# A change to a kernel

A Trainium2 kernel in Tile. Each change is traced through the code before it is run; then its result is given, and at the end why.

## The inputs

From the reference program:

~~~python
D_MODEL = 1024
BATCH = 1
SEQ = 1024
DEPTH = 1
CHUNK = 64
Q_BLOCK = 128
NORM_EPS = 1e-6
MLA_HEADS = 8
MLA_Q_RANK = 384
MLA_KV_RANK = 256
MLA_NOPE = 64
MLA_ROPE = 32
MLA_QK_DIM = MLA_NOPE + MLA_ROPE
MLA_V = 64
ROPE_THETA = 10000.0
FOX_HEADS = 8
FOX_HEAD_DIM = 64
FOX_WIDTH = FOX_HEADS * FOX_HEAD_DIM
SSM_HEADS = 16
SSM_HEAD_DIM = 64
SSM_INNER = SSM_HEADS * SSM_HEAD_DIM
SSM_GROUPS = 2
SSM_STATE = 128
SSM_CONV = 4
SSM_XBC = SSM_INNER + 2 * SSM_GROUPS * SSM_STATE
D_FF = 2816
FFN_CONV = 3
N_BRANCH = 3
MLA_OUT = MLA_HEADS * MLA_V
MLA_IN = MLA_Q_RANK + MLA_KV_RANK + MLA_ROPE
FOX_IN = 3 * FOX_WIDTH + FOX_HEADS
SSM_IN = SSM_INNER + SSM_XBC + SSM_HEADS
GATE_IN = N_BRANCH * D_MODEL
D_IN = MLA_IN + FOX_IN + SSM_IN + GATE_IN
kernel_name = "hybrid_mla_fox_ssd_gated_block"
~~~

The reference program's inputs, by name, type and shape:

~~~text
x: float32 [1, 1024, 1024]
positions: int32 [1, 1024]
norm_mix_g: float32 [1, 1024]
w_in: float32 [1, 1024, 7864]
b_gate: float32 [1, 3072]
mla_q_norm_g: float32 [1, 384]
mla_w_uq: float32 [1, 384, 768]
mla_kv_norm_g: float32 [1, 256]
mla_w_ukv: float32 [1, 256, 1024]
mla_q_gain: float32 [1, 96]
mla_k_gain: float32 [1, 96]
fox_q_gain: float32 [1, 64]
fox_k_gain: float32 [1, 64]
fox_b_f: float32 [1, 8]
ssm_conv_w: float32 [1, 4, 1536]
ssm_conv_b: float32 [1, 1536]
ssm_dt_bias: float32 [1, 16]
ssm_A_log: float32 [1, 16]
ssm_D: float32 [1, 16]
ssm_norm_g: float32 [1, 1024]
w_br_mla: float32 [1, 512, 1024]
w_br_fox: float32 [1, 512, 1024]
w_br_ssm: float32 [1, 1024, 1024]
w_out: float32 [1, 1024, 1024]
norm_ffn_g: float32 [1, 1024]
ffn_w_up: float32 [1, 1024, 5632]
ffn_conv_w: float32 [1, 3, 5632]
ffn_conv_b: float32 [1, 5632]
ffn_w_down: float32 [1, 2816, 1024]
~~~

## The kernel

This version passes the check below. Parts that the changes do not touch are left out, as marked.

~~~python
import math
from contextlib import ExitStack
import numpy as np
import concourse.bass as bass
import concourse.tile as tile
from concourse import mybir
from concourse.masks import make_identity
from concourse._compat import with_exitstack
F32 = mybir.dt.float32
F32R = mybir.dt.float32r
BF16 = mybir.dt.bfloat16
I32 = mybir.dt.int32
# ... lines 13 to 15 left out
PSUM = bass.MemoryType.PSUM
DRAM = bass.MemoryType.DRAM
P = 128
D = 1024
S = 1024
NT = S // P
NK = D // P
# ... lines 23 to 29 left out
NFH = NFF // 2
def f32(ap):
    return ap.bitcast(F32)
@with_exitstack
def block_kernel(ctx: ExitStack, tc: tile.TileContext, x, positions, norm_mix_g, w_in, b_gate,
# ... lines 35 to 39 left out
    V, A, G, T, SY = nc.vector, nc.scalar, nc.gpsimd, nc.tensor, nc.sync
    def TP(name, bufs, **kw):
        if kw.get("space") != DRAM:
            kw["reuse_waits"] = "tile"
        return tc.tile_pool(name=name, bufs=bufs, **kw)
# ... lines 45 to 53 left out
    def scratch(shape, name, dt=F32):
        return dp.tile(shape, dt, name=name, tag=name)
# ... lines 56 to 62 left out
    g_d = [scratch([NK, P, S], f"g_d{b}") for b in range(3)]
    att_d = [scratch([512, S], f"att_d{b}") for b in range(2)]
    cum_d = scratch([2, P, P], "cum_d")
    ys_d = scratch([NK, P, S], "ys_d")
# ... lines 67 to 80 left out
    G.affine_select(out=tri, in_=ones, compare_op=ALU.is_ge, fill=0.0, base=0,
                    pattern=[[1, P]], channel_multiplier=-1)
    strict = const([P, P], F32, "strict")
    G.affine_select(out=strict, in_=ones, compare_op=ALU.is_gt, fill=0.0, base=0,
                    pattern=[[-1, P]], channel_multiplier=1)
    mssd = const([P, 4, P], BF16, "mssd")
    G.memset(mssd, 0.0)
    G.affine_select(out=mssd, in_=mssd, compare_op=ALU.is_ge, fill=NEG, base=0,
                    pattern=[[0, 4], [1, P]], channel_multiplier=-1)
    mfox = const([P, P], BF16, "mfox")
    G.memset(mfox, 0.0)
    G.affine_select(out=mfox, in_=mfox, compare_op=ALU.is_ge, fill=NEG, base=0,
                    pattern=[[-1, P]], channel_multiplier=1)
# ... lines 94 to 96 left out
    def bcast(src, n, name, pool=None):
# ... lines 98 to 103 left out
    pc_n = const([P, NK], F32, "pc_n")
# ... lines 105 to 109 left out
    def uid(s):
        cnt[0] += 1
        return f"{s}_{cnt[0]}"
    def split(h, l, src, he=None, le=None):
        he = he or A
        le = le or V
        i = A.activation(h, src, AF.Copy) if he is A else he.tensor_copy(h, src)
        return i, le.tensor_sub(l, src, f32(h))
    def rsqrt(pool, y, v, n):
        yi = pool.tile([P, n], I32, name=uid("rs_i"), tag="rs_i")
        V.tensor_single_scalar(yi, v.bitcast(I32), 1, op=ALU.logical_shift_right)
# ... lines 121 to 123 left out
        for _ in range(3):
# ... lines 125 to 131 left out
    def mm3(ps, lh, ll, rh, rl, nk):
        n = 3 * nk
        i = 0
        for k in range(nk):
            for a, b in ((lh, rh), (lh, rl), (ll, rh)):
                T.matmul(ps, a(k), b(k), start=(i == 0), stop=(i == n - 1))
                i += 1
# ... lines 139 to 142 left out
    def norm_tile(pool, tag, spool, psp, xt, gbc, h, l, t, ptag):
# ... lines 144 to 149 left out
        A.activation(xn, xt, AF.Square, accum_out=ss)
# ... lines 151 to 158 left out
        half, c0 = t // 4, (t % 4) * P
        for g in range(2):
            pt = psp.tile([P, 4, P], F32, name=uid("pt"), tag=ptag, bufs=2)
# ... lines 162 to 164 left out
            hs = h[half][:, 4 * g:4 * g + 4, c0:c0 + P]
# ... lines 166 to 169 left out
    def tok(hl, t):
        half, c0 = t // 4, (t % 4) * P
# ... lines 172 to 175 left out
    psp = pjp.enter_context(TP("psb", 1, space=PSUM))
    def acc(name="acc", tag="mm"):
        return psp.tile([P, 512], F32, name=uid(name), tag=tag, bufs=4 if tag == "mm" else 2)
    def tps(shape=None):
        return psp.tile(shape or [P, 4, P], F32, name=uid("tp"), tag="tp", bufs=2)
# ... lines 181 to 234 left out
        V.scalar_tensor_tensor(out=ra, in0=rc, scalar=-1.0, in1=rc, op0=ALU.mult, op1=ALU.max)
# ... lines 236 to 238 left out
        A.activation(cos, ra, AF.Sin, bias=hpi, scale=-1.0)
# ... lines 240 to 244 left out
        pt = psp.tile([P, 84], F32, name="pcp", tag="tp", bufs=2)
        T.transpose(pt, pr, ident[0:84, 0:84])
        A.activation(pc_g, pt, AF.Copy, scale=0.5)
# ... lines 248 to 257 left out
        pt = psp.tile([P, NK], F32, name="pcn", tag="tp", bufs=2)
        T.transpose(pt, pr, ident[0:NK, 0:NK])
        A.activation(pc_n, pt, AF.Copy)
        for col, src, sc in ((gq_col, mla_q_gain, 96.0 ** -0.5), (gk_col, mla_k_gain, 1.0)):
# ... lines 262 to 265 left out
        for col, src, sc in ((fq_col, fox_q_gain, 0.125), (fk_col, fox_k_gain, 1.0)):
# ... lines 267 to 292 left out
                raw = mp.tile([P, 1, 512], F32, name=uid("raw"), tag="raw", bufs=3)[:, 0, :]
# ... lines 294 to 303 left out
        def load_cols(k0, k1, c0=0, c1=672):
# ... lines 305 to 307 left out
                raw = mp.tile([P, 1, 672], F32, name=uid("raw"), tag="sq", bufs=1)
            else:
                raw = mp.tile([P, 1, 512], F32, name=uid("raw"), tag="raw", bufs=3)[:, :, 0:c1 - c0]
# ... lines 311 to 383 left out
            raw = fvp.tile([P, 2, 256], F32, name=uid("raw"), tag="vr", bufs=2)
# ... lines 385 to 397 left out
                raw = zrp.tile([P, 2, 512], F32, name=uid("raw"), tag="zr", bufs=4)
            else:
                raw = f32(fpl.tile([P, 2, 512], F32R, name=uid("raw"), tag=("wh", "wl")[k // 2 % 2]))
            SY.dma_start(raw, w_inv[:, k:k + 2, c0:c0 + 512])
            raws.append((k, raw))
    def heads_turn(t, qn, kn):
        for src, col, dsts in ((qn, gq_col, (q_h, q_l)), (kn, gk_col, (k_h, k_l))):
            for g in range(2):
# ... lines 406 to 409 left out
                sl = mp.tile([96, 4, P], F32R, name=uid("sl"), tag="sl")
# ... lines 411 to 415 left out
    with ExitStack() as pm:
# ... lines 417 to 431 left out
        for t in range(NT):
# ... lines 433 to 443 left out
            for i in range(2):
# ... lines 445 to 449 left out
                hs = slice(4 * i, 4 * i + 4)
# ... lines 451 to 492 left out
        k, raw = raws.pop(0)
# ... lines 494 to 499 left out
    for _ in range(NK // 2):
# ... lines 501 to 503 left out
    fpl = pfl.enter_context(TP("fill", 2, side="right"))
# ... lines 505 to 513 left out
    def ft(n, shape=(P, NT, 24), d=F32):
        return fp.tile(list(shape), d, name=n, tag=n)
# ... lines 516 to 520 left out
        V.scalar_tensor_tensor(out=yn, in0=yv, scalar=-1.0, in1=yv, op0=ALU.mult, op1=ALU.min)
# ... lines 522 to 531 left out
        V.scalar_tensor_tensor(out=q_, in0=q_, scalar=1.0, in1=s_, op0=ALU.add, op1=ALU.mult)
        V.tensor_scalar_max(mn[:, :, 8:24], yv[:, :, 8:24], 0.0)
        V.scalar_tensor_tensor(out=dt, in0=q_[:, :, 8:24], scalar=2.0, in1=mn[:, :, 8:24],
                               op0=ALU.mult, op1=ALU.add)
        V.tensor_scalar_min(mn[:, :, 0:8], yv[:, :, 0:8], 0.0)
        V.scalar_tensor_tensor(out=lf, in0=q_[:, :, 0:8], scalar=-2.0, in1=mn[:, :, 0:8],
                               op0=ALU.mult, op1=ALU.add)
# ... lines 539 to 543 left out
        V.scalar_tensor_tensor(out=dtA, in0=dt, scalar=-1.0,
                               in1=Ab.unsqueeze(1).to_broadcast([P, NT, 16]), op0=ALU.mult, op1=ALU.mult)
# ... lines 546 to 555 left out
        Fh, Fl = (fpl.tile([8, S], F32R, name=n, tag="t4", bufs=4) for n in ("Fh", "Fl"))
# ... lines 557 to 586 left out
        pt = tps([P, P])
# ... lines 588 to 591 left out
    with px:
# ... lines 593 to 605 left out
        waiting = []
        def turned(which, t, qn):
# ... lines 608 to 612 left out
            sl = xp.tile([P, 4, P], F32R, name=uid("fsl"), tag="fsl", bufs=2)
# ... lines 614 to 620 left out
        with tc.manual_schedule(engines={mybir.EngineType.PE, mybir.EngineType.DVE, mybir.EngineType.Activation}):
            for i, which in enumerate((3, 0, 1, 4)):
                wh, wl = w5[i]
                for t in range(NT):
# ... lines 625 to 635 left out
                    if waiting and waiting[0][0] <= units - 2:
                        turned(*waiting.pop(0)[1:])
# ... lines 638 to 644 left out
                    else:
# ... lines 646 to 656 left out
                        waiting.append((units, which, t, qn))
    pf.close()
    pjp.close()
    def load_w(pool, src, nk=NK, he=None, le=None):
        raw = pool.tile([P, nk, P], F32, name=uid("wr"), tag="wr")
        SY.dma_start(raw, src)
        h = pool.tile([P, nk, P], F32R, name=uid("wh"), tag="wh")
        l = pool.tile([P, nk, P], F32R, name=uid("wl"), tag="wl")
        split(h, l, raw, he, le)
        return h, l
# ... lines 667 to 682 left out
        if h is not None and any(e is h for e in queue):
            run_until(h[0])
    class Ring:
# ... lines 686 to 688 left out
        def get(self):
            pool, shape, dt, tag, bufs = self.a
# ... lines 691 to 697 left out
    def fill_load(c0):
        raw, rl = f_wr.get()
        SY.dma_start(raw, w_inv[:, :, c0:c0 + P])
        h, _ = f_wh.get()
        l, _ = f_wl.get()
        later(4.0, lambda: A.activation(h, raw, AF.Copy))
        rl[0] = later(5.3, lambda: V.tensor_sub(l, raw, f32(h)))
        return h, l, rl
    def conv_done(j, u, ul, t0):
        a, al = f_t4.get()
# ... lines 708 to 727 left out
        al[0] = step(1.0, out(512, S))
        ul[0] = step(0.0, lambda: SY.dma_start(xbc_d[j], u))
    def all_fill():
        conv = [("c", j, C_XBC + j * P) for j in range(12)]
        gates = [(b, j, C_G + b * D + j * P) for b in (1, 0, 2) for j in range(NK)]
        blocks = list(gates)
        for n in range(12):
            blocks.insert(20 * n // 11, conv[n])
        nxt = fill_load(blocks[0][2])
        for n, (kind, j, c0) in enumerate(blocks):
            wh, wl, rl = nxt
            if n + 1 < len(blocks):
                nxt = fill_load(blocks[n + 1][2])
            force(rl[0])
            u, ul = f_t4.get()
            for half in range(2):
                ps, pl = f_ps.get()
                hs = slice(512 * half, 512 * half + 512)
# ... lines 746 to 751 left out
                if kind == "c":
                    fn = lambda ps=ps, hs=hs, u=u: A.activation(u[:, hs], ps, AF.Copy)
                else:
                    fn = lambda ps=ps, hs=hs, u=u, r=8 * kind + j: A.activation(
                        u[:, hs], ps, AF.Tanh, bias=pc_g[:, r:r + 1], scale=0.5)
                pl[0] = later(1.4, fn)
                if half == 1:
                    if kind == "c":
                        conv_done(j, u, ul, 2.2)
                    else:
                        ul[0] = later(2.0, lambda u=u, g=g_d[kind][j]: SY.dma_start(g, u))
                yield 1.3
    fill = all_fill()
    owed = [0.0]
    def advance(gen):
        c = next(gen, None)
        if c is not None:
# ... lines 769 to 771 left out
    def merge(streams, fill_us):
        st = [[e[0], max(e[1], 0.01), 0.0, e[2] if len(e) > 2 else 0.0] for e in streams]
        owed[0] += fill_us
        if owed[0] > 0.65:
            st.append([fill, owed[0], 0.0, 0.0])
        while st:
            s_ = min(st, key=lambda e: e[3] + (1.0 - e[3]) * e[2] / e[1])
            if s_[0] is fill and s_[2] >= s_[1] - 0.65:
# ... lines 780 to 783 left out
            if c is None:
# ... lines 785 to 787 left out
    class Head:
        pass
    def load_head(pool, br, h):
        o = Head()
        o.br, o.h = br, h
        t = [pool.tile([P, S], F32R, name=uid(n), tag=n) for n in ("qk0", "qk1", "qk2", "qk3")]
# ... lines 794 to 800 left out
        for i, r, src in parts:
            n = src.shape[1]
            SY.dma_start(f32(t[i][r:r + n, :]), src[h])
# ... lines 804 to 813 left out
    def score_row(o, i, pn):
# ... lines 815 to 817 left out
        p_, _ = a_pm.get()
        nmx, _ = a_nmx.get()
        rs, rl = a_rs.get()
        pss = []
        qs = slice(i * P, i * P + P)
        for ci, (a, b) in enumerate(chunks):
            ps, pl = a_s.get()
            w = max(b - a, 256)
            last = ci == len(chunks) - 1
            for i_, (q_, k_) in enumerate(o.passes):
                T.matmul(ps[:, :w], q_[:, qs], k_[:, a:a + w], start=i_ == 0,
                         stop=not last and i_ == len(o.passes) - 1)
            if last:
                T.matmul(ps[:, b - a - P:b - a], identb, mask, start=False, stop=True)
            c = len(o.passes) * w / 2400
            later(c + 0.1, lambda ps=ps, ci=ci, a=a, b=b: V.reduce_max(
                nmx[:, ci:ci + 1], ps[:, :b - a], axis=AX, negate=True))
            pss.append((ps, pl))
            if not last:
# ... lines 837 to 844 left out
        def norm():
# ... lines 846 to 848 left out
            G.tensor_scalar(p_[:, 0:n * P], p_[:, 0:n * P], rs[:, 3:4], 0.0, op0=ALU.mult, op1=ALU.add)
        rl[0] = later(c + 2.6, norm)
        pn.append((p_, rl))
# ... lines 852 to 855 left out
    def values(o, jp, pn):
        po = o_acc[:, jp % 2, :]
        def pv(kp, th, tl):
            full = kp < jp
            k0, k1 = 2 * kp, 2 * kp + 1
            T.matmul(po, o.vv[:, k0, :], th[:, 0:256], start=kp == 0, stop=False)
# ... lines 862 to 868 left out
            T.matmul(po, o.vv[:, k0, :], tl[:, 0:256], start=False, stop=not full)
        def done():
            o1, l1 = a_o1.get()
            o2, l2 = a_o2.get()
            later(0.3, lambda: A.activation(o1, po[64:128, :], AF.Copy))
            o_last[jp % 2] = later(0.31, lambda: A.activation(o2, po[0:64, :], AF.Copy))
            def fin():
                V.tensor_add(o2, o2, o1)
                SY.dma_start(att_d[o.br][o.h * 64:o.h * 64 + 64, jp * 256:jp * 256 + 256], o2)
            l1[0] = l2[0] = later(2.2, fin)
        for _, rl in pn:
            force(rl[0])
        for kp in range(jp + 1):
# ... lines 882 to 887 left out
            th, _ = a_th.get()
            tl, _ = a_tl.get()
            c = 0.11 * off / P
            later(c + 0.05, lambda th=th, pt=pt, off=off: A.activation(th[:, :off], pt[:, :off], AF.Copy))
            pl[0] = later(c + 0.6, lambda th=th, tl=tl, pt=pt, off=off: V.tensor_sub(
                tl[:, :off], pt[:, :off], f32(th[:, :off])))
            pend.append((pv, kp, th, tl, pl, jp, done if kp == jp else None))
# ... lines 895 to 901 left out
    def run_pv():
        pv, kp, th, tl, pl, jp, done = pend.pop(0)
# ... lines 904 to 907 left out
        if done is not None:
# ... lines 909 to 915 left out
    with ExitStack() as pt__:
        atp = pt__.enter_context(TP("atp", 2))
        psp = pt__.enter_context(TP("psa", 1, space=PSUM))
        atp_lead = atp.tile([P, 64], F32, name="lead4", tag="lead4", bufs=1)
        a_pm = Ring(atp, [P, S], F32, "pm", 6)
# ... lines 921 to 924 left out
        a_s = Ring(psp, [P, 512], F32, "s", 3)
        a_tp = Ring(psp, [P, 512], F32, "tp", 2)
        o_acc = psp.tile([P, 2, 256], F32, name="o", tag="o")
        with tc.manual_schedule(engines={mybir.EngineType.PE, mybir.EngineType.DVE}):
# ... lines 929 to 931 left out
            heads = {0: load_head(atp, *names[0])}
            load_values(atp, heads[0])
            done = []
            for n in range(len(units) + 2):
                st, share = [], 0.0
                if n < len(units):
                    hn_, jp = units[n]
                    if jp == 0 and hn_ + 1 < 16:
                        heads[hn_ + 1] = load_head(atp, *names[hn_ + 1])
                    if jp == 3 and hn_ + 1 < 16:
                        load_values(atp, heads[hn_ + 1])
                    pn = []
                    done.append((heads[hn_], jp, pn))
                    share += cost_s(jp)
                    st.append((scores(heads[hn_], jp, pn), cost_s(jp, len(heads[hn_].passes))))
                if n >= 2:
                    share += cost_v(done[n - 2][1])
                    st.append((values(*done[n - 2]), cost_v(done[n - 2][1])))
# ... lines 950 to 955 left out
    with ExitStack() as ps__:
        pool = ps__.enter_context(TP("ssp", 2))
        psp = ps__.enter_context(TP("pss", 1, space=PSUM))
        Db = bcast(ssm_D[0], 16, "Db", pool)
        ind, _ = f_t4.get()
# ... lines 961 to 980 left out
        def load_xs(o, c):
            o.xs, _ = f_t4.get()
            o.xs = o.xs.rearrange("p (j s) -> p j s", j=8)
            SY.dma_start(o.xs, xbc_d[0:8, :, c * P:c * P + P].rearrange("j p s -> p j s"))
        def hb(t, c, hs=slice(0, 16)):
            return t[:, c, hs].unsqueeze(2).to_broadcast([P, hs.stop - hs.start, 64])
        def ssd_a(o, c):
# ... lines 988 to 991 left out
            for g in range(2):
                pt = psp.tile([P, 512], F32, name=uid("stp"), tag="ts", bufs=2)
                for j in range(4):
                    T.transpose(pt[:, j * P:j * P + P], o.xs[:, 4 * g + j, :], ident)
                A.activation(xT[:, 512 * g:512 * g + 512], pt, AF.Copy)
# ... lines 997 to 1003 left out
            split(o.xdt[:, :, 0:64], o.xdt[:, :, 64:128], xd)
# ... lines 1005 to 1010 left out
            for g in range(2):
                hs = slice(8 * g, 8 * g + 8)
                pcb = psp.tile([P, 512], F32, name=uid("pcb"), tag="seg", bufs=2)
# ... lines 1014 to 1017 left out
                A.activation(o.bT[:, g, :], pcb[:, P:2 * P], AF.Copy)
                yield 0.33
                for q in range(2):
                    pse = psp.tile([P, 512], F32, name=uid("pse"), tag="seg", bufs=2)
# ... lines 1022 to 1030 left out
                    split(Eh, El, E)
                    o.E.append((Eh, El))
                    yield 0.43
        def ssd_b(o, c, prev):
            zt, _ = f_t4.get()
            SY.dma_start(zt, z_d[c * P:c * P + P, :])
            for g in range(2):
                hs = slice(8 * g, 8 * g + 8)
                for q in range(2):
                    py = psp.tile([P, 4, P], F32, name=uid("py"), tag="py", bufs=2)
# ... lines 1041 to 1044 left out
                    h4 = slice(8 * g + 4 * q, 8 * g + 4 * q + 4)
# ... lines 1046 to 1048 left out
                if prev is not None:
                    po = psp.tile([P, 512], F32, name=uid("pof"), tag="ts", bufs=2)
                    T.matmul(po, o.bc[:, 2 + g, :], prev.hst[:, hs, :], start=True, stop=True)
                    tmp = pool.tile([P, 8, 64], F32, name=uid("yo"), tag="yo", bufs=1)
                    V.tensor_mul(tmp, po.rearrange("p (h d) -> p h d", d=64), hb(ea, c, hs))
                    V.tensor_add(o.y[:, hs, :], o.y[:, hs, :], tmp)
                    yield 0.86
            if c + 1 < NT:
                o.hst = pool.tile([P, 16, 64], F32, name=uid("hst"), tag="hst")
                for g in range(2):
                    hs = slice(8 * g, 8 * g + 8)
                    ps_ = psp.tile([P, 512], F32, name=uid("pst"), tag="ts", bufs=2)
                    T.matmul(ps_, o.bT[:, g, :], o.xdd[:, hs, :], start=True, stop=True)
                    psv = ps_.rearrange("p (h d) -> p h d", d=64)
                    if prev is None:
                        V.tensor_copy(o.hst[:, hs, :], psv)
                    else:
                        V.tensor_mul(o.hst[:, hs, :], prev.hst[:, hs, :], hb(cdec, c, hs))
                        V.tensor_add(o.hst[:, hs, :], o.hst[:, hs, :], psv)
                    yield 0.86
            yf = o.y.rearrange("p h d -> p (h d)")
            V.scalar_tensor_tensor(out=yf, in0=yf, scalar=0.5, in1=zt, op0=ALU.mult, op1=ALU.mult)
            o.yT = pool.tile([P, 8, P], F32, name=uid("yT"), tag="yT", bufs=1)
            ss = pool.tile([P, 1], F32, name=uid("yss"), tag="yss")
            A.activation(o.yT.rearrange("p j s -> p (j s)"), yf, AF.Square, accum_out=ss)
            v = pool.tile([P, 1], F32, name=uid("yv1"), tag="yv1")
            V.tensor_scalar(v, ss, 1.0 / D, EPS, op0=ALU.mult, op1=ALU.add)
            r = pool.tile([P, 1], F32, name=uid("yr1"), tag="yr1")
            rsqrt(pool, r, v, 1)
            A.activation(yf, yf, AF.Copy, scale=r)
        def ssd_c(o, c):
            yf = o.y.rearrange("p h d -> p (h d)")
            for g in range(2):
# ... lines 1082 to 1088 stand in the diff
            obj = {c: Head() for c in range(NT)}
            load_bc(obj[0], 0)
            seg_rows(0)
            for q in range(4):
                seg_cols(0, q)
            load_xs(obj[0], 0)
            merge([], 10.0)
            for c in range(NT + 2):
                st = []
                if c < NT:
                    st.append((ssd_a(obj[c], c), 3.26))
                if 0 <= c - 2 < NT:
                    st.append((ssd_c(obj[c - 2], c - 2), 0.88, 0.6 if c <= NT else 0.9))
                if 0 <= c - 1 < NT:
                    st.append((ssd_b(obj[c - 1], c - 1, obj.get(c - 2)), 6.6, 0.25 if c < NT else 0.1))
                merge(st, FILL_SSD[c])
            for _ in range(4):
# ... lines 1106 to 1157 stand in the diff
    def whl():
        turn[0] += 1
        pool, bufs = (fp3, 1) if turn[0] % 3 == 0 else (fpl, 2)
        return (pool.tile([P, NK, P], F32R, name=uid(n), tag=n, bufs=bufs) for n in ("wh", "wl"))
    pt3 = ExitStack()
    t3p = pt3.enter_context(TP("t3p", 1, side="right"))
    T3f = t3p.tile([P, 4, 512], F32, name="T3f", tag="T3f")
    psp = ctx.enter_context(TP("psf", 1, space=PSUM))
    h2h, h2l = mh, ml
    def norm2(t, xt):
        xn = fpl.tile([P, D], F32, name=uid("xn"), tag="t4", bufs=4)
        ss = t3p.tile([P, 1], F32, name=uid("nss"), tag="nss", bufs=2)
        A.activation(xn, xt, AF.Square, accum_out=ss)
        v = t3p.tile([P, 1], F32, name=uid("nv"), tag="nv", bufs=2)
        V.tensor_scalar(v, ss, 1.0 / D, EPS, op0=ALU.mult, op1=ALU.add)
        r = t3p.tile([P, 1], F32, name=uid("nr"), tag="nr", bufs=2)
        rsqrt(t3p, r, v, 1)
        V.scalar_tensor_tensor(out=xn, in0=xt, scalar=r, in1=gff, op0=ALU.mult, op1=ALU.mult)
        half, c0 = t // 4, (t % 4) * P
        cs = slice(c0, c0 + P)
        pts = []
        for g in range(2):
            pt = psp.tile([P, 4, P], F32, name=uid("pt"), tag="mm", bufs=2)
# ... lines 1181 to 1183 left out
            pts.append(pt)
            if half == 0 or g == 1:
                hs = h2h[half][:, 4 * g:4 * g + 4, cs]
                A.activation(hs, pt, AF.Copy)
                V.tensor_sub(h2l[half][:, 4 * g:4 * g + 4, cs], pt, f32(hs))
        if half == 1:
            b12 = xrp.tile([P, 4, P], F32, name=uid("b12"), tag="b12", bufs=1)
            A.activation(b12, pts[0], AF.Copy)
# ... lines 1192 to 1195 left out
            hs = h2h[1][:, 0:4, cs]
            A.activation(hs, b12, AF.Copy)
            V.tensor_sub(h2l[1][:, 0:4, cs], b12, f32(hs))
    upv = ffn_w_up[0].rearrange("(k p) c -> p k c", p=P)
    def raws(i):
        out_ = []
        if i % 2 and i > 1:
            two = t3p.tile([P, 2, NK, P], F32, name=uid("wr2"), tag="T3f")
        for n, j in enumerate((i, i + NFF)):
            if i % 2 and i > 1:
                raw = two[:, n]
            else:
                raw = fpl.tile([P, NK, P], F32, name=uid("wr"), tag="wr", bufs=2)
            SY.dma_start(raw, upv[:, :, j * P:j * P + P])
            out_.append(raw)
        return out_
    def halves(raw, n=NK):
        if n == 4:
            h, l = (upb.tile([P, n, P], F32R, name=uid(t), tag=t) for t in ("h22", "l22"))
        else:
# ... lines 1216 to 1228 stand in the diff
    FIRST = 4
    order2 = tc.manual_schedule(engines={mybir.EngineType.PE})
    order2.__enter__()
    po_ = ExitStack()
    ops = [po_.enter_context(TP(f"op{i}", 1)) for i in range(5)]
    wov = w_out[0].rearrange("(k p) c -> p k c", p=P)
    oh, ol = [], []
    for nh in range(2):
        hl = []
        for kk in range(2):
            h, l = (ops[4 if nh else 2 * kk + i].tile([P, 4, 512], F32R, name=uid(n), tag=f"{n}{nh}{kk}")
                    for i, n in enumerate(("woh", "wol")))
            hl.append((h, l))
            for k in range(0, 4, 2):
                late = nh == 0 and kk == 1
                raw = fpl.tile([P, 2, 512], F32, name=uid("raw"), tag="t4" if late else "wr", bufs=4 if late else 2)
                SY.dma_start(raw, wov[:, 4 * kk + k:4 * kk + k + 2, 512 * nh:512 * nh + 512])
                if nh == 0:
                    for i in range(2):
                        e = split(h[:, k + i, :], l[:, k + i, :], raw[:, i, :])
                    if kk == 0 and k == 2:
                        pass
                else:
                    split(h[:, k:k + 2, :], l[:, k:k + 2, :], raw)
        oh.append([hl[k // 4][0][:, k % 4, :] for k in range(NK)])
        ol.append([hl[k // 4][1][:, k % 4, :] for k in range(NK)])
    xrp = po_.enter_context(TP("x2p", 1))
    gff = bcast(norm_ffn_g[0], D, "gff", xrp)
    x2r = [None] * NT
    first = {}
    FORDER = (1, 2, 0, 3)
    units = [(t, nh) for nh in range(2) for t in range(3)] + [(t, nh) for t in range(3, NT) for nh in range(2)]
    head = [psp.tile([P, 512], F32, name=uid("wo"), tag="up", bufs=6) for _ in range(3)]
    def wo_part(p, t, nh, k0, k1):
        th, tl = tok(mh, t), tok(ml, t)
        for k in range(k0, k1):
# ... lines 1265 to 1268 left out
    for t, nh in units:
        ns = slice(512 * nh, 512 * nh + 512)
        if nh == 0 and 4 <= t < 4 + FIRST:
            n = FORDER[t - 4]
            if n == 0:
                r0 = raws(pairs[0])
                raw = r0[0]
            else:
                raw = fpl.tile([P, NK, P], F32, name=uid("wr"), tag="t4", bufs=4)
                SY.dma_start(raw, upv[:, :, pairs[n] * P:pairs[n] * P + P])
            first[n] = halves(raw) if n < 3 else raw
        if nh == 0:
            x2r[t] = xrp.tile([P, D], F32, name=uid("x2"), tag="x2", bufs=4)
            SY.dma_start(x2r[t], x[0, t * P:(t + 1) * P, :])
        early = nh == 0 and t < 3
        p = head[t] if early else psp.tile([P, 512], F32, name=uid("wo"), tag="up", bufs=6)
        wo_part(p, t, nh, 4 if early else 0, NK)
        V.tensor_add(x2r[t][:, ns], p, x2r[t][:, ns])
        if nh == 1:
# ... lines 1288 to 1295 stand in the diff
    def p1(n):
        a_[n] = bank("ua")
        product(a_[n], first[n], 0, *B11)
    for n in FORDER[:3]:
        p1(n)
    norm2(NT - 1, x2r[NT - 1])
    po_.close()
    pcb = ExitStack()
# ... lines 1304 to 1314 stand in the diff
        A.activation(done_[n][:, 512:], a_[n], AF.Copy)
    def p2(n):
        product(a_[n], first[n], 4, *B21, first=False)
        A.activation(done_[n][:, 0:512], a_[n], AF.Copy)
    for n in FORDER[:3]:
        keep_p1(n)
    p2(1)
    hB = halves(r0[1])
    p2(2)
    cbp = pcb.enter_context(TP("cb", 1))
    cbh = cbp.tile([P, 12, 512], F32R, name="cbh", tag="cbh")
    cbl = cbp.tile([P, 12, 512], F32R, name="cbl", tag="cbl")
    upa = pcb.enter_context(TP("upa", 1))
    T2, T3, T4 = [(rows(cbh, k), rows(cbl, k)) for k in (0, 4, 8)]
    tf = [T3f[:, k, :] for k in range(4)]
    def t_split(t):
        for k in range(4):
            i = A.activation(t[0][k], tf[k], AF.Copy)
            if t is not T3:
# ... lines 1334 to 1343 left out
    def tmp(name, bufs=1):
        return upa.tile([P, 512], F32, name=uid(name), tag=name, bufs=bufs)
    def finish_pair(i, cg, cv):
        av = []
        for j, c in ((i, cg), (i + NFF, cv)):
            a = fpl.tile([P, S], F32, name=uid("fa"), tag="t4", bufs=4)
            A.activation(a, c, AF.Identity, bias=pc_f2[:, 44 + j:45 + j], scale=pc_f2[:, j:j + 1])
            for d in (1, 2):
                w = pc_f1[:, 44 * (2 - d) + j:44 * (2 - d) + j + 1]
                V.scalar_tensor_tensor(out=a[:, d:], in0=c[:, :S - d], scalar=w, in1=a[:, d:],
                                       op0=ALU.mult, op1=ALU.add)
            av.append(a)
# ... lines 1356 to 1358 left out
    b0 = bank("ub")
    product(b0, hB, 0, *B11)
    f1 = tmp("e5")
    A.activation(f1, b0, AF.Copy)
    p2(0)
    t_split(T3)
    product(b0, hB, 4, *B21, first=False)
    cv = fpl.tile([P, S], F32, name=uid("cv"), tag="t4", bufs=4)
    A.activation(cv[:, 0:512], b0, AF.Copy)
    t_sums(True)
    c0_ = bank("uc")
    product(c0_, first[0], 0, *T1)
    first[3] = halves(first[3])
    product(c0_, first[0], 4, *B22, first=False)
# ... lines 1373 to 1375 left out
    d0 = bank("ud")
    product(d0, hB, 0, *T1)
    product(d0, hB, 4, *B22, first=False)
    p2(3)
    V.tensor_add(done_[0][:, 512:], c0_, done_[0][:, 512:])
    V.tensor_add(cv[:, 512:], d0, f1)
    plain = (pairs[0], done_[0], cv)
    for n, i in list(enumerate(pairs))[1:]:
        early = n < FIRST
        ri, rj = raws(i)
        if early:
            cg = done_[n]
        else:
            hA = halves(ri)
            cg = upb.tile([P, S], F32, name=uid("cg"), tag="cg", bufs=FIRST)
            a0 = bank("ua")
            product(a0, hA, 0, *B11)
            A.activation(cg[:, 512:], a0, AF.Copy)
        e1 = cg[:, 512:]
        S12, S34 = sums(ri, rj)
        hS12 = halves(S12)
        hS34 = halves(S34)
        h22 = halves(rj[:, 4:8, :], 4)
# ... lines 1399 to 1401 left out
        else:
            b0 = bank("ub")
            product(b0, hS12, 4, *T2)
        if not early:
            product(a0, hA, 4, *B21, first=False)
        c0_ = bank("uc")
        product(c0_, hS12, 0, *T1)
        if n == 1:
            b0 = bank("ub")
            product(b0, hS12, 4, *T2)
        d0 = bank("ud")
        product(d0, hS34, 0, *T3)
        e5 = tmp("e5")
        A.activation(e5, c0_, AF.Copy)
        e7 = tmp("e7")
        A.activation(e7, d0, AF.Copy)
        product(c0_, hS34, 4, *B22, first=False)
        if n == 1:
            finish_pair(*plain)
        X = tmp("X", 2)
        V.tensor_add(X, b0, e1)
        product(d0, h22, 0, *T4, first=False)
        cv = fpl.tile([P, S], F32, name=uid("cv"), tag="t4", bufs=4)
        if not early:
            A.activation(cg[:, 0:512], a0, AF.Copy)
        Y = tmp("Y")
        G.tensor_add(Y, e5, e7)
        G.tensor_add(cv[:, 512:], X, Y)
        V.tensor_add(cg[:, 512:], c0_, X)
        V.tensor_add(cv[:, 0:512], d0, X)
# ... lines 1432 to 1434 left out
    wsrc = {"P1": lambda k: wd[k, :, 0:512], "P2": lambda k: wd[k + NFH, :, 0:512],
# ... lines 1436 to 1443 left out
    def load_step(n):
        name, k = steps[n // NFH], n % NFH
        early = n < EARLY
        if early:
            h, l = (e.rearrange("p k s -> p (k s)") for e in whl())
            raw = fpl.tile([P, S], F32, name=uid("dr"), tag="wr" if n < 2 else "t4", bufs=2 if n < 2 else 4)
        else:
            h, l = (dr[0].tile([P, S], F32R, name=uid("dr"), tag=t, bufs=5) for t in ("dh", "dl"))
            raw = dr[0].tile([P, S + 512], F32, name=uid("dr"), tag="dr", bufs=5)
        x0, w0, *x1 = (raw[:, 512 * i:512 * i + 512] for i in range(2 if early else 3))
        src = raw[:, 0:S]
        if name == "P5":
            kept[k] = sp[0].tile([P, S], F32, name=uid("sk"), tag=f"sk{k}")
        if name in ("P5", "P6"):
            src = kept[k]
            w0 = src[:, 512:]
        blocks = {"P1": ((0, 0),), "P2": ((0, 1),), "P5": ((1, 0), (1, 1)), "P6": ((0, 0),), "P3": ((0, 1),),
                  "P7": ((0, 0), (1, 0)), "P4": ((1, 1),)}[name]
        for x_, rc in zip((x0, *x1), blocks):
            SY.dma_start(x_, ablock(*rc, k))
        SY.dma_start(w0, wsrc[name](k))
        if name == "P5":
            G.tensor_add(src[:, 0:512], x0, x1[0])
        elif name == "P6":
            G.tensor_sub(src[:, 0:512], src[:, 0:512], x0)
# ... lines 1469 to 1472 left out
        split(h, l, src)
# ... lines 1474 to 1478 left out
    dr[0] = ctx.enter_context(TP("dr", 1))
    sp[0] = ctx.enter_context(TP("sk", 1))
    ep = ctx.enter_context(TP("ep", 1))
    def group(name):
        out_ = []
        for m in range(4):
            tg, bf = ("mm", 2) if m < 2 and name != "P5" else ("up", 6)
            out_.append(psp.tile([P, 512], F32, name=uid("dn"), tag=tg, bufs=bf))
# ... lines 1487 to 1497 left out
    for pi, name in enumerate(steps):
# ... lines 1499 to 1501 left out
        ps = banks[{"P2": "P1", "P3": "P5", "P7": "P6", "P4": "P6"}.get(name, name)]
# ... lines 1503 to 1508 left out
        for k in range(NFH):
            n = pi * NFH + k
            if n >= EARLY:
                loaded.append(load_step(n))
# ... lines 1513 to 1518 left out
            for m, j in todo:
                h, l = loaded[pi * NFH + j]
                ts_ = slice(m * P, m * P + P)
                for q, (a, b) in enumerate(((h, h), (h, l), (l, h))):
                    T.matmul(ps[m], a[:, ts_], b[:, 512:], start=first_ and j == 0 and q == 0,
                             stop=j == NFH - 1 and q == 2, skip_group_check=not first_)
        for m in range(4):
            if name == "P1":
                A.activation(X_[m], ps[m], AF.Copy)
            elif name == "P6":
                V.tensor_add(X_[m], ps[m], X_[m])
            elif name == "P5":
                A.activation(Y_[m], ps[m], AF.Copy)
            elif name == "P2":
                V.tensor_add(res[m], ps[m], res[m])
                store(res[m], m, *rc)
            elif name == "P3":
                V.tensor_add(res[m], ps[m], res[m])
                G.tensor_add(res[m], res[m], X_[m])
                store(res[m], m, *rc)
            elif name == "P7":
                V.tensor_add(Y_[m], ps[m], Y_[m])
# ... lines 1541 to 1543 left out
            else:
                V.tensor_add(res[m], ps[m], X_[m])
                store(res[m], m, *rc)
    order2.__exit__(None, None, None)
_INS = ['x', 'positions', 'norm_mix_g', 'w_in', 'b_gate', 'mla_q_norm_g', 'mla_w_uq', 'mla_kv_norm_g',
        'mla_w_ukv', 'mla_q_gain', 'mla_k_gain', 'fox_q_gain', 'fox_k_gain', 'fox_b_f', 'ssm_conv_w',
        'ssm_conv_b', 'ssm_dt_bias', 'ssm_A_log', 'ssm_D', 'ssm_norm_g', 'w_br_mla', 'w_br_fox',
        'w_br_ssm', 'w_out', 'norm_ffn_g', 'ffn_w_up', 'ffn_conv_w', 'ffn_conv_b', 'ffn_w_down']
_OUTS = [((1, 1024, 1024), 'float32')]
def kernel(**inputs):
# ... lines 1554 to 1559 left out
    for name in _INS:
        a = np.ascontiguousarray(inputs[name])
        arrays[f"in_{name}_dram"] = a
        args.append(nc.dram_tensor(f"in_{name}_dram", a.shape, _mybir.dt.from_np(a.dtype), kind="ExternalInput").ap())
    for i, (shape, dtype) in enumerate(_OUTS):
        d = _mybir.dt.from_np(np.dtype(dtype))
        args.append(nc.dram_tensor(f"out_{i}_dram", shape, d, kind="ExternalOutput").ap())
# ... lines 1567 to 1570 left out
~~~

## The check

Each version is built for the chip and then run in the instruction-level simulator with its race detector on. The run must end, and the outputs must be finite and agree with the reference within bounds. A version can fail by a data race, a semaphore race, a deadlock, NaN or inf, wrong values, a read of memory that it has not written, or a refusal by the build. The simulator fills memory that was never written with NaN and refuses most reads of bytes that still belong to an earlier tile. Tile gives a tile its slot at its first write; tiles of one tag take their slots in the order in which the code first writes them, while other ready work may be reordered; a deadlock over slots is found when the kernel is built.

## Change 1, to the kernel above

~~~diff
--- before.py
+++ after.py
@@ -1082,7 +1082,8 @@
                 pt = psp.tile([P, 512], F32, name=uid("stp"), tag="ts", bufs=2)
                 for j in range(4):
                     T.transpose(pt[:, j * P:j * P + P], yf[:, (4 * g + j) * P:(4 * g + j + 1) * P], ident)
-                A.activation(o.yT[:, 4 * g:4 * g + 4, :], pt.rearrange("p (j s) -> p j s", j=4), AF.Copy)
+                for j in range(4 * g, 4 * g + 4):
+                    A.activation(o.yT[:, j, :], pt[:, j % 4 * P:j % 4 * P + P], AF.Copy, scale=pc_n[:, j:j + 1])
                 yield 0.44
             SY.dma_start(ys_d[:, :, c * P:c * P + P].rearrange("j p s -> p j s"), o.yT)
         with tc.manual_schedule(engines={mybir.EngineType.PE}):
@@ -1106,52 +1107,195 @@
                 if advance(fill) is None:
                     break
     mix.close()
+    def product(ps, hl, k0, rh, rl, first=True):
+        n = 0
+        for k in range(4):
+            h, l = hl[0][:, k0 + k, :], hl[1][:, k0 + k, :]
+            for a, b in ((h, rh[k]), (h, rl[k]), (l, rh[k])):
+                T.matmul(ps, a, b, start=first and n == 0, stop=n == 11, skip_group_check=not first)
+                n += 1
+    def rows(t, k0):
+        return [t[:, k0 + k, :] for k in range(4)]
+    def weight_sums(S12, S34, ri, rj):
+        G.tensor_add(S12[:, 0:4, :], rj[:, 0:4, :], rj[:, 4:8, :])
+        G.tensor_sub(S12[:, 4:8, :], S12[:, 0:4, :], ri[:, 0:4, :])
+        G.tensor_sub(S34[:, 0:4, :], ri[:, 0:4, :], rj[:, 0:4, :])
+        G.tensor_sub(S34[:, 4:8, :], ri[:, 4:8, :], S12[:, 4:8, :])
     with ExitStack() as pe_:
+        slots = [pe_.enter_context(TP(f"slot{i}", 1)) for i in range(4)]
         mgs = [pe_.enter_context(TP(f"mg{i}", 1)) for i in range(4)]
-        mp_ = pe_.enter_context(TP("mgp", 1))
+        trp = pe_.enter_context(TP("tr", 1))
         psp = pe_.enter_context(TP("pse", 6, space=PSUM))
         merged = [mgs[j // 2].tile([P, S], F32, name=f"mg{j}", tag=f"mg{j}") for j in range(NK)]
+        def slot(i, shape, d=F32R):
+            return slots[i].tile(shape, d, name=uid("op"), tag="op", bufs=4)
         while advance(fill) is not None:
             pass
         run_until(clk[0] + 100.0)
         mh, ml = alloc_hn()
-        for b, wsrc, nk in ((1, w_br_fox, 4), (0, w_br_mla, 4), (2, w_br_ssm, 8)):
-            ah, al = [], []
-            for k in range(nk):
-                raw = fpl.tile([P, S], F32, name=uid("ar"), tag="t4", bufs=4)
-                SY.dma_start(raw, ys_d[k] if b == 2 else att_d[b][k * P:k * P + P, :])
-                h = mp_.tile([P, S], F32R, name=uid("ah"), tag="ah", bufs=8)
-                l = mp_.tile([P, S], F32R, name=uid("al"), tag="al", bufs=8)
-                if b == 2:
-                    A.activation(h, raw, AF.Copy, scale=pc_n[:, k:k + 1])
-                    V.scalar_tensor_tensor(out=l, in0=raw, scalar=pc_n[:, k:k + 1], in1=f32(h),
-                                           op0=ALU.mult, op1=ALU.subtract)
-                else:
-                    split(h, l, raw)
-                ah.append(h)
-                al.append(l)
-            wv = wsrc[0].rearrange("(k p) c -> p k c", p=P)
-            for j in range(NK):
-                wh, wl = load_w(fpl, wv[:, :, j * P:j * P + P], nk)
-                g = fpl.tile([P, S], F32, name=uid("gl"), tag="t4", bufs=4)
-                SY.dma_start(g, g_d[b][j])
-                for half in range(2):
-                    hs = slice(512 * half, 512 * half + 512)
-                    ps = psp.tile([P, 512], F32, name=uid("ybr"), tag="half")
-                    mm3(ps, lambda k: wh[:, k, :], lambda k: wl[:, k, :],
-                        lambda k: ah[k][:, hs], lambda k: al[k][:, hs], nk)
-                    m = merged[j][:, hs]
-                    V.scalar_tensor_tensor(out=m if b == 1 else g[:, hs], in0=g[:, hs], scalar=1.0, in1=ps,
-                                           op0=ALU.add, op1=ALU.mult)
-                    if b == 0:
-                        G.tensor_add(m, m, g[:, hs])
-                    if b == 2:
-                        V.tensor_add(m, m, g[:, hs])
-                        i0 = A.activation(mh[half][:, j, :], m, AF.Copy, scale=0.5)
-                        i1 = V.scalar_tensor_tensor(out=ml[half][:, j, :], in0=m, scalar=0.5,
-                                                    in1=f32(mh[half][:, j, :]), op0=ALU.mult, op1=ALU.subtract)
-                        if j == NK - 1 and half == 0:
-                            last = (i0, i1)
+        where = {1: (0, 0), 3: (0, 4), 4: (1, 0), 2: (1, 4)}
+        tsum = {i: (rows(mh[a], k), rows(ml[a], k)) for i, (a, k) in where.items()}
+        MANUAL = {mybir.EngineType.PE, mybir.EngineType.DVE, mybir.EngineType.Activation}
+        pieces = {}
+        def sums_load(n):
+            k, q = n // 4, n % 4 * P
+            r = pieces[n] = trp.tile([P, 4, P], F32, name=uid("tr"), tag="tr", bufs=3)
+            for i in range(2):
+                SY.dma_start(r[:, 2 * i:2 * i + 2, :],
+                             ys_d[k + 4 * i].rearrange("p (h c) -> p h c", h=2)[:, :, q:q + P])
+            G.tensor_sub(r[:, 0:2, :], r[:, 1:4:2, :], r[:, 0:2, :])
+        def sums_dst(n, a):
+            k, q = n // 4, n % 4 * P
+            return mh[a][:, k:k + 5:4, q:q + P], ml[a][:, k:k + 5:4, q:q + P]
+        def sums_take(n, a):
+            r = pieces[n]
+            if a:
+                V.tensor_sub(r[:, 3, :], r[:, 3, :], r[:, 0, :])
+                V.tensor_sub(r[:, 2, :], r[:, 2, :], r[:, 3, :])
+            split(*sums_dst(n, a), r[:, 2 * a:2 * a + 2, :])
+        def tok_block(k, half, sl):
+            raw = fpl.tile([P, 2, 512], F32, name=uid("ar"), tag="t4", bufs=4)
+            SY.dma_start(raw, ys_d[k:k + 2, :, 512 * half:512 * half + 512].rearrange("k p c -> p k c"))
+            h, l = slot(sl, [P, 2, 512]), slot(sl, [P, 2, 512])
+            split(h, l, raw)
+            return [(h[:, i, :], l[:, i, :]) for i in range(2)]
+        def whole(b, k):
+            raw = fpl.tile([P, S], F32, name=uid("ar"), tag="t4", bufs=4)
+            SY.dma_start(raw, att_d[b][k * P:k * P + P, :])
+            h, l = slot(2 * (1 - b), [P, S]), slot(2 * (1 - b) + 1, [P, S])
+            split(h, l, raw)
+            return h, l
+        wvs = [w[0].rearrange("(k p) c -> p k c", p=P) for w in (w_br_mla, w_br_fox, w_br_ssm)]
+        def weights(s):
+            return load_w(fpl, wvs[1 - s // NK][:, :, s % NK * P:s % NK * P + P], 4)
+        heads = {1: [whole(1, k) for k in range(4)], 0: []}
+        ready = {0: weights(0)}
+        blocks = []
+        order1 = tc.manual_schedule(engines=MANUAL)
+        order1.__enter__()
+        for s in range(2 * NK):
+            b, j = 1 - s // NK, s % NK
+            if s + 1 < 2 * NK:
+                ready[s + 1] = weights(s + 1)
+            g = fpl.tile([P, S], F32, name=uid("gl"), tag="t4", bufs=4)
+            SY.dma_start(g, g_d[b][j])
+            sums_load(s)
+            if s:
+                sums_take(s - 1, 0)
+            wh, wl = ready.pop(s)
+            for half in range(2):
+                hs = slice(512 * half, 512 * half + 512)
+                ps = psp.tile([P, 512], F32, name=uid("ybr"), tag="half")
+                mm3(ps, lambda k: wh[:, k, :], lambda k: wl[:, k, :],
+                    lambda k: heads[b][k][0][:, hs], lambda k: heads[b][k][1][:, hs], 4)
+                m = merged[j][:, hs]
+                V.scalar_tensor_tensor(out=m if b == 1 else g[:, hs], in0=g[:, hs], scalar=1.0, in1=ps,
+                                       op0=ALU.add, op1=ALU.mult)
+                if b == 0:
+                    G.tensor_add(m, m, g[:, hs])
+                if half == 0 and s:
+                    sums_take(s - 1, 1)
+                if half == 0 and 2 <= s < 6:
+                    heads[0].append(whole(0, s - 2))
+                if half == 0 and 9 <= s < 13:
+                    blocks += tok_block(2 * (s - 9), 0, (s - 9) // 2)
+        for a in range(2):
+            sums_take(2 * NK - 1, a)
+        def halfbank():
+            return psp.tile([P, 512], F32, name=uid("ybr"), tag="half")
+        def rounded(js, half):
+            for j in js:
+                m = merged[j][:, 512 * half:512 * half + 512]
+                A.activation(mh[half][:, j, :], m, AF.Copy, scale=0.5)
+                V.scalar_tensor_tensor(out=ml[half][:, j, :], in0=m, scalar=0.5, in1=f32(mh[half][:, j, :]),
+                                       op0=ALU.mult, op1=ALU.subtract)
+        def operand(raw):
+            h, l = (fpl.tile([P, NK, P], F32R, name=uid(n), tag=n) for n in ("wh", "wl"))
+            split(h, l, raw)
+            return h, l
+        def add(o, src, c, half):
+            hs = slice(512 * half, 512 * half + 512)
+            V.scalar_tensor_tensor(out=o.g[c][:, hs], in0=o.g[c][:, hs], scalar=1.0, in1=src,
+                                   op0=ALU.add, op1=ALU.mult)
+            V.tensor_add(merged[c][:, hs], merged[c][:, hs], o.g[c][:, hs])
+        def pair_raws(j):
+            o = Head()
+            o.j, o.r = j, [fpl.tile([P, NK, P], F32, name=uid("wr"), tag="wr") for _ in range(2)]
+            for r, c in zip(o.r, (j, j + 4)):
+                SY.dma_start(r, wvs_ssm[:, :, c * P:c * P + P])
+            return o
+        def pair_sums(o):
+            o.g = {}
+            for c in (o.j, o.j + 4):
+                o.g[c] = fpl.tile([P, S], F32, name=uid("gl"), tag="t4", bufs=4)
+                SY.dma_start(o.g[c], g_d[2][c])
+            o.S12, o.S34 = (fpl.tile([P, NK, P], F32, name=uid(n), tag="t4", bufs=4) for n in ("S12", "S34"))
+            weight_sums(o.S12, o.S34, *o.r)
+        wvs_ssm = wvs[2]
+        o = pair_raws(0)
+        o.hA = operand(o.r[0])
+        pair_sums(o)
+        o.hS12 = operand(o.S12)
+        prev = None
+        for j in range(4):
+            tail = j == 3
+            a0, c0_, d0, b0 = (halfbank() for _ in range(4))
+            product(a0, o.hA, 0, *[[blk[i] for blk in blocks[0:4]] for i in range(2)])
+            if prev:
+                V.tensor_add(e5, prev.d0, X)
+            else:
+                for k in (4, 6):
+                    blocks += tok_block(k, 1, 2)
+                (e1, X), (e5, e7), (Y, _) = ([t[:, i, :] for i in range(2)]
+                                             for t in (slot(3, [P, 2, 512], F32) for _ in range(3)))
+                last22 = slot(3, [P, NK, P])
+                Y11, Y21, Y22 = ([[blk[i] for blk in blocks[4 * n:4 * n + 4]] for i in range(2)] for n in range(3))
+            o.hS34 = operand(o.S34)
+            if prev:
+                add(prev, e1, prev.j, 1)
+                add(prev, Y, prev.j + 4, 1)
+                add(prev, e5, prev.j + 4, 0)
+            h22 = last22[:, 0:4, :], last22[:, 4:8, :]
+            split(*h22, o.r[1][:, 4:8, :])
+            if tail:
+                order1.__exit__(None, None, None)
+                order1 = tc.manual_schedule(engines={mybir.EngineType.PE})
+                order1.__enter__()
+            A.activation(e1, a0, AF.Copy)
+            product(c0_, o.hS12, 0, *tsum[1])
+            A.activation(e5, c0_, AF.Copy)
+            if tail:
+                rounded(range(3), 0)
+            else:
+                nxt = pair_raws(j + 1)
+            product(a0, o.hA, 4, *Y21, first=False)
+            add(o, a0, j, 0)
+            product(d0, o.hS34, 0, *tsum[3])
+            A.activation(e7, d0, AF.Copy)
+            G.tensor_add(Y, e5, e7)
+            if tail:
+                rounded((3, 4, 5, 6), 0)
+            else:
+                nxt.hA = operand(nxt.r[0])
+                pair_sums(nxt)
+            product(c0_, o.hS34, 4, *Y22, first=False)
+            product(b0, o.hS12, 4, *tsum[2])
+            V.tensor_add(X, b0, e1)
+            V.tensor_add(e1, c0_, X)
+            G.tensor_add(Y, X, Y)
+            if not tail:
+                nxt.hS12 = operand(nxt.S12)
+            product(d0, h22, 0, *tsum[4], first=False)
+            o.d0, prev = d0, o
+            if not tail:
+                o = nxt
+        V.tensor_add(e5, d0, X)
+        add(o, e5, 7, 0)
+        rounded((7,), 0)
+        add(o, e1, 3, 1)
+        add(o, Y, 7, 1)
+        rounded(range(NK), 1)
+        order1.__exit__(None, None, None)
     psg.close()
     fp3 = ctx.enter_context(TP("fill3", 1, side="right"))
     turn = [0]
@@ -1216,13 +1360,6 @@
             h, l = whl()
         split(h, l, raw)
         return h, l
-    def product(ps, hl, k0, rh, rl, first=True):
-        n = 0
-        for k in range(4):
-            h, l = hl[0][:, k0 + k, :], hl[1][:, k0 + k, :]
-            for a, b in ((h, rh[k]), (h, rl[k]), (l, rh[k])):
-                T.matmul(ps, a, b, start=first and n == 0, stop=n == 11, skip_group_check=not first)
-                n += 1
     def bank(name):
         return psp.tile([P, 512], F32, name=uid(name), tag="up", bufs=6)
     pairs = list(range(NFF))
@@ -1288,8 +1425,6 @@
             SY.dma_start(x2_d[t], x2r[t])
             if t > 0:
                 norm2(t - 1, x2r[t - 1])
-    def rows(t, k0):
-        return [t[:, k0 + k, :] for k in range(4)]
     B11, B21 = [(rows(h2h[0], k), rows(h2l[0], k)) for k in (0, 4)]
     T1, B22 = [(rows(h2h[1], k), rows(h2l[1], k)) for k in (0, 4)]
     a_, done_ = {}, {}
@@ -1304,11 +1439,8 @@
     upb = pcb.enter_context(TP("upb", 1))
     def sums(ri, rj):
         S12 = upb.tile([P, NK, P], F32, name=uid("S12"), tag="S12")
-        G.tensor_add(S12[:, 0:4, :], rj[:, 0:4, :], rj[:, 4:8, :])
-        G.tensor_sub(S12[:, 4:8, :], S12[:, 0:4, :], ri[:, 0:4, :])
         S34 = upb.tile([P, NK, P], F32, name=uid("S34"), tag="S34")
-        G.tensor_sub(S34[:, 0:4, :], ri[:, 0:4, :], rj[:, 0:4, :])
-        G.tensor_sub(S34[:, 4:8, :], ri[:, 4:8, :], S12[:, 4:8, :])
+        weight_sums(S12, S34, ri, rj)
         return S12, S34
     def keep_p1(n):
         done_[n] = upb.tile([P, S], F32, name=uid("cg"), tag="cg", bufs=FIRST)
~~~

### Trace

1. The hunks, in order.
 - `ssd_c`: one copy of [P,4,P] becomes four ACT copies with `scale=pc_n[:, j:j+1]` into `o.yT`; it touches `stp` banks, tag `ts`.
 - Definitions of `product`, `rows` and `weight_sums` move above the merge.
 - The merge is rewritten. It has four `slot` pools (tag `op`, 4 bufs), pool `tr` (3 bufs) and PSUM tag `half` (6 bufs). The fill pool tags are `wr`, `wh`, `wl` and `t4`. `mh`/`ml` hold operand sums and later the result. The ssm branch becomes a seven-product block scheme under `manual_schedule`.
 - The old `product` is removed.
 - The old `rows` is removed.
 - `sums` calls `weight_sums`.

2. Norm gain. `pc_n` was applied when rows of `ys_d` were read; now `A.activation(o.yT[:, j, :], pt[:, j % 4 * P:...], scale=pc_n[:, j:j + 1])` applies it before storing. For g=1, j runs 4..7 and reads columns 0, 128, 256, 384, and `o.yT[:, j]` is channel block j on partitions. `pc_n` is written in the set-up by `A.activation(pc_n, pt, AF.Copy)`. The gain appears once, since `tok_block` and `sums_load` apply none. This closes.

3. Token sums. In `sums_load(n)`, r0..r3 hold B11, B12, B21, B22 of row block k=n//4, columns q. `G.tensor_sub(r[:, 0:2, :], r[:, 1:4:2, :], r[:, 0:2, :])` gives r0=B12-B11=T1 and r1=B22-B12=T3. Is r1 overwritten before it is read? Block 0 of the output reads r1 first, and block 1 reads r3 and r1 while writing r1, so an ascending walk is right.
 `sums_take(n,1)` gives r3=B22-T1=T2 and r2=B21-T2, the negated fourth sum. `sums_dst` puts T1, T3 at `mh[0]` rows k, k+4 and T4, T2 at `mh[1]` rows k, k+4. `where` says 1:(0,0), 3:(0,4), 4:(1,0), 2:(1,4), which agrees. n=0 is taken at s=1, n=7 at s=8, and n=15 after the loop.

4. Weight sums. S12 holds A21+A22 and that minus A11; S34 holds A11-A21 and A12-S2. The outputs are a0=P1+P2; X=P6+P1; e1=c0_+X with c0_=P5+P3; Y=X+(P5+P7); e5=d0+X with d0=P7+A22·(B21-T2). These are C11, C12, C22 and C21 of the scheme. `add` sends them to (j,0), (j,1), (j+4,1) and (j+4,0). The arithmetic closes.

5. Slots of `op`. `whole(1,k)` fills pools 0 and 1 with four tiles each, last read at s=7. `whole(0,k)` at s=2..5 fills pools 2 and 3, last read at s=15. `tok_block` at s=9,10 uses pool 0 and at s=11,12 pool 1, two tiles a call. The blocks at j=0 put four in pool 2; pool 3 takes three work tiles and `last22`. Each pool needs only tiles whose readers come earlier. This closes.

6. PSUM tag `half`. First writes in iteration j run a0, c0_, d0, b0. With the previous d0 that is five of six buffers at most, and `V.tensor_add(e5, prev.d0, X)` frees the old one. This closes.

7. Tag `t4`, 4 bufs. Before j=0 it holds g0, g4, S12, S34. S12 is released once `o.hS12 = operand(o.S12)` and `weight_sums` have read it. The first extra `tok_block(4,1,2)` can take that slot, and the second can take the first one's slot after its split. No wait points forward here.

8. Tags `wh` and `wl`. `operand` allocates `fpl.tile([P, NK, P], F32R, name=uid(n), tag=n)` with no `bufs`, and `fpl = pfl.enter_context(TP("fill", 2, side="right"))`, so two slots per tag. The later `whl` states the same number: `(fpl, 2)`.
 By hand at j=0: `o.hA = operand(o.r[0])` takes one slot and `o.hS12 = operand(o.S12)` the other. The weights of the s loop are finished with by then. Next comes `o.hS34 = operand(o.S34)`, a third pair. Which of the first two is finished with? `hS12` has both its reads later: `product(c0_, o.hS12, 0, ...)` and `product(b0, o.hS12, 4, ...)`. `hA` has been read by `product(a0, o.hA, 0, ...)` but is read again by `product(a0, o.hA, 4, *Y21, first=False)`, which stands after `hS34`. So the first write of `hS34`, the ACT copy in `split`, must wait for the second `hA` product.

9. Can that product run while ACT waits? It adds into a0, and `A.activation(e1, a0, AF.Copy)` must read P1 from a0 first, since e1 is P1 alone. That copy is written after `operand(o.S34)` and after `split(*h22, ...)`. ACT is in `MANUAL`, entered through `order1 = tc.manual_schedule(engines=MANUAL)`, and the switch to PE alone comes only at `tail`, j=3. So at j=0 ACT keeps its written order, and the e1 copy stays behind the `hS34` copy.

10. The cycle:
 - ACT copy into hS34's `wh` waits for a `wh` slot, hence for the second `hA` product or hS12's last product.
 - PE's second `hA` product waits for the e1 copy, as a reader before an overwrite.
 - The e1 copy waits behind the `hS34` copy on ACT.

 Would hS12 free a slot instead? Its last read, `product(b0, o.hS12, 4, *tsum[2])`, is behind the second `hA` product on PE, which is also manual, so no. Could another engine do the copy? `split(h, l, raw)` with defaults puts h on ACT and l on DVE, and DVE's `l` waits on h. Nothing breaks the loop.

11. Does the later FFN use of the scheme contradict this count? There `whl` rotates between `fp3` with one buffer and `fpl` with two, so three pairs are available. The new merge has only two, and `fp3` is opened after `psg.close()`, later than this code. The counts are consistent.

12. The remaining places. At `nxt.hA = operand(nxt.r[0])` a slot is also lacking, but the next PE product, c0_ with `o.hS34`, needs the e5 copy, which is earlier on ACT, so PE can go on and free a pair: a stall only. `rounded(range(3), 0)` overwrites `mh[0]` rows 0..2 after T1's last product, and `(3, 4, 5, 6)` after T3's; the rows of half 1 follow T4's. These are ordered by tile accesses. `i0`, `i1` and `last` vanish; any reader of `last` outside this block would be in left-out lines, and no printed one remains.

13. Weighing. The arithmetic, the `op` slots and the PSUM tag hold. The `wh`/`wl` cycle is met on the first trip of the pair loop, with ACT and PE orders fixed, so it does not depend on timing. A wait over slots of this kind is found when the kernel is built. The forecast is a deadlock at `o.hS34 = operand(o.S34)`.

Verdict before the run: it deadlocks (chance of passing: 5 in 100).

### Result

The version deadlocked.

~~~text
DeadlockException: Deadlock detected!
Tile wr_4493_14369 (needed by I-14371, InstDMACopy from kernel.py::1225) is waiting for a slot of tag 'wr' of pool 'fill' (bufs=2); all of that tag's slots are held by wr_4467_14295, wr_4492_14368.
Tile wh_4490_14348 (needed by I-14350, InstActivation from kernel.py::116) is waiting for a slot of tag 'wh' of pool 'fill' (bufs=2); all of that tag's slots are held by wh_4468_14298, wh_4474_14312.
Tile gl_4497_14406 (needed by I-14407, InstDMACopy from kernel.py::1231) is waiting for a slot of tag 't4' of pool 'fill' (bufs=4); all of that tag's slots are held by S34_4473_14307, gl_4470_14302, gl_4471_14304, gl_4496_14404.
If the tiles on a line above must be live at the same time, raise bufs= for their tag or give some of them another tag.
  line 1699, in kernel: with _tile.TileContext(nc, schedule_with_timeline_sim=True) as tc:
~~~

## Trying a fix

Steps 8 to 10 found it: `wh_4490` is hS34, held off by `wh_4468` (hA) and `wh_4474` (hS12). The `t4` line shows what step 7 missed: `gl_4470`, `gl_4471` outlive their trip, so six tiles need four slots. Both orders need mending.

~~~diff
--- before.py
+++ after.py
@@ -1237,12 +1237,9 @@
         pair_sums(o)
         o.hS12 = operand(o.S12)
-        prev = None
         for j in range(4):
             tail = j == 3
             a0, c0_, d0, b0 = (halfbank() for _ in range(4))
             product(a0, o.hA, 0, *[[blk[i] for blk in blocks[0:4]] for i in range(2)])
-            if prev:
-                V.tensor_add(e5, prev.d0, X)
-            else:
+            if j == 0:
                 for k in (4, 6):
                     blocks += tok_block(k, 1, 2)
@@ -1251,9 +1248,4 @@
                 last22 = slot(3, [P, NK, P])
                 Y11, Y21, Y22 = ([[blk[i] for blk in blocks[4 * n:4 * n + 4]] for i in range(2)] for n in range(3))
-            o.hS34 = operand(o.S34)
-            if prev:
-                add(prev, e1, prev.j, 1)
-                add(prev, Y, prev.j + 4, 1)
-                add(prev, e5, prev.j + 4, 0)
             h22 = last22[:, 0:4, :], last22[:, 4:8, :]
             split(*h22, o.r[1][:, 4:8, :])
@@ -1270,4 +1262,5 @@
                 nxt = pair_raws(j + 1)
             product(a0, o.hA, 4, *Y21, first=False)
+            o.hS34 = operand(o.S34)
             add(o, a0, j, 0)
             product(d0, o.hS34, 0, *tsum[3])
@@ -1276,7 +1269,4 @@
             if tail:
                 rounded((3, 4, 5, 6), 0)
-            else:
-                nxt.hA = operand(nxt.r[0])
-                pair_sums(nxt)
             product(c0_, o.hS34, 4, *Y22, first=False)
             product(b0, o.hS12, 4, *tsum[2])
@@ -1285,8 +1275,13 @@
             G.tensor_add(Y, X, Y)
             if not tail:
+                nxt.hA = operand(nxt.r[0])
+            product(d0, h22, 0, *tsum[4], first=False)
+            if not tail:
+                V.tensor_add(e5, d0, X)
+                add(o, e1, j, 1)
+                add(o, Y, j + 4, 1)
+                add(o, e5, j + 4, 0)
+                pair_sums(nxt)
                 nxt.hS12 = operand(nxt.S12)
-            product(d0, h22, 0, *tsum[4], first=False)
-            o.d0, prev = d0, o
-            if not tail:
                 o = nxt
         V.tensor_add(e5, d0, X)
~~~

With hS34 written after the second hA product, and each trip's gates used up before the next `pair_sums`, every wait over `wh`, `wl`, `wr` and `t4` points backward in the code. The four `t4` slots then hold two gates, S12 and S34. The arithmetic is unchanged. What remains is risk the deadlock may have hidden: a fault in the left-out lines or in the values. A pass is likelier. Chance of passing: 80 in 100.

The patched version passed the check.

The pass confirms that the new orders clear the `wh` cycle; the `t4` part was never run alone, and the patched version was not run on a chip. The cause reads too much into the `t4` line: "shows what step 7 missed". That line still lists `S34_4473`, which the stalled hS34 split must read; the six tiles come from the code. The patch cures the fault, but moving `nxt.hA` orders more than needed. It gives up the adds deferred into the next trip and the early `nxt.hA`.

## Why change 1 failed

The rule is in the message: a tile waits for a slot of its tag. That wait never ends if the release of every slot of the tag needs something that a manual order keeps behind the new tile's first write or behind a reader of the new tile. Before the change the merge's products needed only one `wh`/`wl` pair at a time, with two slots, and PE, DVE and ACT were not manual there. For `t4`, by the code alone: gates read only behind the next `nxt.hS12` split cannot free slots for its source.

On a chip. The build stops while the instructions are being ordered, so no program exists and nothing reaches a chip.

The trace in hindsight. The forecast was right. Steps 8 to 10 decided it and hold: two slots, the third pair, and the e1 copy behind it on ACT.

Step 7 stops at the `tok_block` calls and so misses a later `t4` cycle, which no run showed alone. `pair_sums(nxt)` needs four more slots while g0 and g4 stay live until `add(prev, ...)`. Only S12 and S34 are freed, and the two new `gl` tiles take those. `nxt.S12` would then wait for adds that stand on manual DVE behind the `nxt.hS12` split. The patched version lacks this: in the first three trips it does all four adds before `pair_sums(nxt)`, and the last trip has no next pair.

Step 12 calls the wait at `nxt.hA` a stall only. That holds by the code, so the patched version did not need to move that line. The same step's remark on a reader of `last` rests on left-out lines.

To carry over. When operands are prepared ahead under a manual order, check for each new tile that some slot of its tag is freed by accesses that do not themselves depend on the new tile. Such a dependence can run through data, or through a manual order that puts them behind the tile's first write or behind one of its readers. For `hS34` it ran through ACT, which fills the tile; for `nxt.S12` it would run through DVE, which only reads it. Follow every tag of the pool into the second trip as well.
